# A change to a kernel

A Trainium2 kernel in raw Bass. Each change is traced through the code before it is run; then its result is given, and at the end why.

## The inputs

From the reference program:

~~~python
D_MODEL = 1024
BATCH = 1
SEQ = 1024
DEPTH = 1
DEC_BATCH = 1
DEC_SEQ = 32
PAST_LEN = 256
CHUNK = 64
HEAD_DIM = 64
H_A = 8
KV_A = 2
GROUP_A = H_A // KV_A
WINDOW = 128
WIN_CHUNKS = WINDOW // CHUNK
BAND = (WIN_CHUNKS + 1) * CHUNK
H_B = 8
SB_BLOCK = 128
N_BUCKETS = 32
MAX_DIST = 128
D_FF = ((8 * D_MODEL + 3 * 256 - 1) // (3 * 256)) * 256
W_QA = H_A * HEAD_DIM
W_KVA = KV_A * HEAD_DIM
W_B = H_B * HEAD_DIM
PROJ_SIZES = (W_QA, W_KVA, W_KVA, W_B, W_B, W_B, D_MODEL, D_MODEL)
PROJ_WIDTH = sum(PROJ_SIZES)
SCALE = 1.0 / math.sqrt(HEAD_DIM)
EPS = 1e-6
NEG = -1e30
kernel_name = 'hybrid_swa_sink_stickbreak_streaming_step'
_drawn_inputs = setup_inputs
def setup_inputs(seed: int = 0) -> dict:
    key = jax.random.key(seed)
    ks = jax.random.split(key, 20)
    f32 = jnp.float32
    nrm = lambda k, shape, s: jax.random.normal(k, shape, f32) * s
    gain = lambda k: 1.0 + nrm(k, (DEPTH, D_MODEL), 0.05)
    return {
        'x_prompt': nrm(ks[0], (BATCH, SEQ, D_MODEL), 1.0),
        'x_sample': nrm(ks[1], (DEC_BATCH, DEC_SEQ, D_MODEL), 1.0),
        'cache_swa_k': nrm(ks[2], (DEPTH, DEC_BATCH, WINDOW, KV_A, HEAD_DIM), 1.0),
        'cache_swa_v': nrm(ks[3], (DEPTH, DEC_BATCH, WINDOW, KV_A, HEAD_DIM), 1.0),
        'cache_sb_k': nrm(ks[4], (DEPTH, DEC_BATCH, PAST_LEN, H_B, HEAD_DIM), 1.0),
        'cache_sb_v': nrm(ks[5], (DEPTH, DEC_BATCH, PAST_LEN, H_B, HEAD_DIM), 1.0),
        'rel_bias': nrm(ks[6], (N_BUCKETS, H_A), 0.3),
        'attn_sink': nrm(ks[7], (DEPTH, H_A), 0.5),
        'norm_mix_pre': gain(ks[8]),
        'norm_mix_post': gain(ks[9]),
        'norm_ffn_pre': gain(ks[10]),
        'norm_ffn_post': gain(ks[11]),
        'w_in': nrm(ks[12], (DEPTH, D_MODEL, PROJ_WIDTH), D_MODEL ** -0.5),
        'w_branch_a': nrm(ks[13], (DEPTH, W_QA, D_MODEL), W_QA ** -0.5),
        'w_branch_b': nrm(ks[14], (DEPTH, W_B, D_MODEL), W_B ** -0.5),
        'w_out': nrm(ks[15], (DEPTH, D_MODEL, D_MODEL), D_MODEL ** -0.5),
        'w_gate_up': nrm(ks[16], (DEPTH, D_MODEL, 2 * D_FF), D_MODEL ** -0.5),
        'w_down': nrm(ks[17], (DEPTH, D_FF, D_MODEL), D_FF ** -0.5),
    }
def setup_inputs(seed=0):
    import zlib
    import numpy as np
    out = dict(_drawn_inputs(seed))
    spreads = {}
    factors = {'attn_sink': 64.0}
    for name, (base, spread) in spreads.items():
        noise = np.random.default_rng([zlib.crc32(name.encode()), seed]).standard_normal(out[name].shape)
        drawn = base * np.exp(spread * noise) if base else spread * noise
        out[name] = __import__('jax').numpy.asarray(drawn.astype(out[name].dtype))
    for name, factor in factors.items():
        out[name] = (out[name] * factor).astype(out[name].dtype)
    return out
~~~

## The kernel

This version passes the check below. Parts that the changes do not touch are left out, as marked.

~~~python
from contextlib import ExitStack
import math
import numpy as np
import concourse.bass as bass
from concourse import mybir
ACT = mybir.ActivationFunctionType
ALU = mybir.AluOpType
AX = mybir.AxisListType
F32 = mybir.dt.float32
F32R = mybir.dt.float32r
P = 128
D = 1024
# ... lines 13 to 29 left out
NBLK = SEQ // P
# ... lines 31 to 49 left out
def build(nc, x_prompt, x_sample, cache_swa_k, cache_swa_v, cache_sb_k, cache_sb_v, rel_bias, attn_sink,
# ... lines 51 to 64 left out
    with ExitStack() as outer:
# ... lines 66 to 91 left out
        with ExitStack() as ctx:
# ... lines 93 to 118 left out
            tb = [bank(ctx, f"a_tb{n}") for n in range(2)]
            ob = bank(ctx, "a_ob")
            tp = (*zb, *tb)
# ... lines 122 to 189 left out
            def _(sp):
# ... lines 191 to 194 left out
                def load_kv(g):
                    for half, at in enumerate((COL_KA + g * HD, COL_VA + g * HD)):
                        sp.dma_start(w_raw[:, 1, SLOT[2], :, half * HD:(half + 1) * HD], W[:, :, at:at + HD]
                                     ).then_inc(raw_loaded[SLOT[2]], 16)
                for t, r in enumerate(ROWS):
# ... lines 200 to 282 left out
            def _(act):
# ... lines 284 to 352 left out
                for g in range(KV_A):
# ... lines 354 to 368 left out
                    act.activation(kch[:, :], tb[1][:, 0:P], ACT.Copy).then_inc(kc_hi, 1)
                    sent = 0
                    for i in range(NT + 1):
# ... lines 372 to 376 left out
                        if i >= 1:
                            for t in range(2):
# ... lines 379 to 381 left out
                                src = tb[s % 2][:, :].rearrange("p (n t) -> p n t", t=P)
# ... lines 383 to 406 left out
            def _(pe):
# ... lines 408 to 445 left out
                for g in range(KV_A):
                    for j, c in order_of(g):
# ... lines 448 to 458 left out
                        for k in range(KT):
                            for n, (w, x) in enumerate(((w_hi, x_hi), (w_lo, x_hi), (w_hi, x_lo))):
# ... lines 461 to 471 left out
                    for n, blocks in enumerate((range(4), range(4, 8), range(8, 9))):
                        pe.wait_ge(wt_out, past(g * NSTEP)) if n < 2 else pe.wait_ge(tok_out, past(g * 4 + (n - 1)))
                        for m, i in enumerate(blocks):
                            last = pe.transpose(tb[n % 2][0:ROWS[i], m * P:(m + 1) * P], kvt[:, toks(i)], ident[:, :])
# ... lines 476 to 479 left out
                    pe.transpose(tb[1][:, 0:P], kc[:, :], ident[:, :]).then_inc(turned, 1)
                    pe.wait_ge(tok_out, past(g * 4 + 4))
                    pe.wait_ge(stack_lo, past(g * ST + ST))
                    for i in range(NT + 1):
# ... lines 484 to 501 left out
                        if i >= 1:
                            for t in range(2):
# ... lines 504 to 509 left out
                                for n, (col, w) in enumerate(parts(i - 1)):
                                    for a in range(2):
                                        last = pe.transpose(tb[s % 2][0:w, (2 * n + a) * P:(2 * n + a) * P + q],
# ... lines 513 to 515 left out
                        if i >= 1:
                            pe.wait_ge(o_out, past(g * NT + (i - 1)))
                            for t in range(2):
# ... lines 519 to 521 left out
                                for n, (col, w) in enumerate(ps):
# ... lines 523 to 532 left out
            def _(dve):
# ... lines 534 to 597 left out
                for g in range(KV_A):
# ... lines 599 to 602 left out
                    for n, blocks in enumerate((range(4), range(4, 8), range(8, 9))):
                        dve.wait_ge(turned, past(g * TURN + (n + 1)))
                        r, m = ROWS[blocks[0]], len(blocks)
                        dve.tensor_copy(kv[0:r, blocks[0]:blocks[0] + m, :],
                                        tb[n % 2][0:r, 0:m * P].rearrange("p (m f) -> p m f", f=P)).then_inc(tok_out, 1)
                    dve.wait_ge(kc_hi, past(g + 1))
                    dve.tensor_tensor(kcl[:, :], tb[1][:, 0:P], kch[:, :].bitcast(F32), ALU.subtract).then_inc(tok_out, 1)
# ... lines 610 to 651 left out
        def load_branches(sp, it, j):
            for b, w in enumerate((w_branch_a, w_branch_b)):
                sp.dma_start(m_raw[j][:, b * (KT // 2):(b + 1) * (KT // 2), :], w[0].rearrange("(k p) n -> p k n", p=P)
                             [:, :, bass.ds(it * (2 * P) + j * P, P)]).then_inc(m_raw_loaded[j], 16)
        with ExitStack() as ctx:
# ... lines 657 to 679 left out
            tb = [bank(ctx, f"b_tb{n}") for n in range(2)]
# ... lines 681 to 709 left out
            NW = 2 * sum(GROUPS)
# ... lines 711 to 789 left out
            def _(act):
# ... lines 791 to 824 left out
                def turned_weights(p, i, a, g):
                    q, b0 = ROWS[i], blocks_of(i)[4 * g:4 * g + 4]
                    act.wait_ge(turned, past(p * NG + NTOK + group(i, a, g) + 1))
                    src = tb[a][:, :].rearrange("p (m t) -> p m t", t=P)
# ... lines 829 to 836 left out
                def pair(p, final):
# ... lines 838 to 853 left out
                    for a in range(2):
                        act.wait_ge(turned, past(p * NG + a + 1))
                        act.activation(kch[:, a, :], tb[a][:, 0:PAST], ACT.Copy).then_inc(kc_hi, 1)
# ... lines 857 to 892 left out
            def _(pe):
                for mine in (gemm_done, turned, z_done, o_done):
                    pe.sem_inc(mine, CREDIT)
                def gemm(p, j, c):
                    for k in range(KT):
                        if j == 2 and c == 2 and k == 3:
                            tok_group(p, 4, range(8, 9))
                        for n, (w, x) in enumerate(((w_hi, x_hi), (w_lo, x_hi), (w_hi, x_lo))):
# ... lines 901 to 903 left out
                def tok_group(p, n, blocks):
                    pe.wait_ge(turned_out, past(p * NTOK + n - 1))
                    for m, i in enumerate(blocks):
                        last = pe.transpose(tb[n % 2][0:ROWS[i], m * P:(m + 1) * P], kvt[:, toks(i)], ident[:, :])
# ... lines 908 to 924 left out
                def turn(p, i, a, g):
# ... lines 926 to 934 left out
                    for m, (col, w) in enumerate(blocks_of(i)[4 * g:4 * g + 4]):
                        last = pe.transpose(tb[a][0:w, m * P:m * P + q], wgt[0:q, s % NS, col:col + w], ident[0:q, 0:q])
# ... lines 937 to 954 left out
                def pair(p):
# ... lines 956 to 962 left out
                    for a in range(2):
                        for b in range(CB):
                            last = pe.transpose(tb[a][:, b * P:(b + 1) * P], kc[:, a, b, :], ident[:, :])
# ... lines 966 to 978 left out
                    for i in range(NT + 1):
# ... lines 980 to 984 left out
                        for j, count in enumerate(FILL[i][0]):
# ... lines 986 to 1006 left out
                        if i >= 1:
                            pe.wait_ge(o_out, past(p * NT + (i - 1)))
                            for g in range(GROUPS[i - 1]):
                                pe.wait_ge(wgt_turned, past(p * NW + group(i - 1, 1, g) + 1))
                                for m, (col, w) in enumerate(b0[4 * g:4 * g + 4]):
# ... lines 1012 to 1021 left out
            def _(dve):
# ... lines 1023 to 1028 left out
                def tok_out(p, n, dst, blocks):
                    dve.wait_ge(turned, past(p * NG + n + 1))
                    r, m = ROWS[blocks[0]], len(blocks)
                    dve.tensor_copy(dst[0:r, blocks[0]:blocks[0] + m, :],
                                    tb[n % 2][0:r, 0:m * P].rearrange("p (m f) -> p m f", f=P)).then_inc(turned_out, 1)
                with dve.Fori(0, NIT) as p:
# ... lines 1035 to 1049 left out
                    for a in range(2):
                        dve.wait_ge(kc_hi, past(p * 2 + a + 1))
                        dve.tensor_tensor(kcl[:, a, :], tb[a][:, 0:PAST], kch[:, a, :].bitcast(F32), ALU.subtract).then_inc(turned_out, 1)
                    dve.wait_ge(kv_stored, past(p * 64))
                    for n, blocks in enumerate((range(4), range(4, 8), range(8, 9))):
# ... lines 1055 to 1058 left out
                    for n, blocks in enumerate((range(4), range(4, 8), range(8, 9))):
# ... lines 1060 to 1078 left out
        with ExitStack() as ctx:
# ... lines 1080 to 1087 left out
            NW = 7
# ... lines 1089 to 1141 left out
            tb = [bank(ctx, f"o_tb{n}") for n in range(2)]
            bg, bu, bm = yb
# ... lines 1144 to 1168 left out
            h_lo = sem("o_h_lo")
            raw_loaded = [sem(f"f_raw_loaded{n}") for n in range(2)]
            s_ready = sem("f_s_ready")
            x_sum = sem("f_x_sum")
            x_rounded = sem("f_x_rounded")
            x_rest = sem("f_x_rest")
# ... lines 1175 to 1179 left out
            v_added = sem("f_v_added")
# ... lines 1181 to 1226 left out
            def raw_w(e, part):
                return raw_unit(e)[:, int(part[1]) - 1, HALF * (int(part[0]) - 1):HALF * int(part[0])]
            def w_slot(m, part):
                if m == NW - 1:
                    return w_end[:, part, :, :]
                return (w_hi, w_lo)[part][:, m // 2, 4 * (m % 2):4 * (m % 2) + 4, :]
            def w_flat(m, part):
                return w_slot(m, part).rearrange("p k n -> p (k n)")
            def w_whole(m):
                whole = w_end_sum[:, 1, :, :] if m == NW - 1 else w_raw[:, 1, m // 2, 4 * (m % 2):4 * (m % 2) + 4, :]
                return whole.rearrange("p k n -> p (k n)")
            def left(m, part, k, c):
                if m == 0:
                    return (x_hi, x_lo)[part][:, 4 + k, t2(c)]
                if m == 1:
                    return (x_hi, x_lo)[part][:, k, t1(c)]
                return xpart(m - 2, part, c)[:, k, :]
            def xrow(n, part, c):
                if c == 0:
                    return 4 * n + 2 * part if n < 4 else 13 + 2 * part
                return 4 * n + 2 * part + 1 if n < 3 else 10 + 2 * n + part
            def rows_read(end):
                return max(2 * (n + 2) + 1 + c for n in range(5) for c in range(2) for part in range(2)
                           if xrow(n, part, c) * TOKENS < end)
            def xpart(n, part, c):
# ... lines 1252 to 1258 stand in the diff
                return u * UNIT + 2 * (m + 1) if not isinstance(u, int) or u else max(multiplied(0, m, c) for c in range(2))
            def unit(it, e):
                return it * 2 + e
            def row(r, c):
                return temps[:, r, t1(c)]
            V, UP, S1, S2 = range(4)
            S_DONE, ALL_ADDED = 10, 12
            def spot_added(i):
                return {3: 1, 2: 2, 1: S_DONE + 1, 0: ALL_ADDED}[i]
# ... lines 1268 to 1275 stand in the diff
            def need(engine, sem, count):
                if not isinstance(count, int) or count > 0:
                    engine.wait_ge(sem, count)
            FH = FT // 2
            PRODUCTS = ((5, ("22",), None), (0, ("12", "22"), ALU.subtract), (4, ("11", "22"), ALU.add), (3, ("21", "11"), ALU.subtract),
                        (2, ("21", "22"), ALU.add), (6, ("11",), None), (7, ("11", "12"), ALU.add))
            ACT_EVICTS = (2, 1, 0, 1, 0, 0, 0)
            DVE_EVICTS = (0, 1, 2, 1, 1, 2, 1)
            STEPS = len(PRODUCTS) * FH
            TOGETHER = (FH - 3,) * 6 + (FH - 4,)
            EVICT_AT = (0, 2, 3, 4)
            ROW_AT = (5 * FH + 7, 5 * FH + 9, 6 * FH, 6 * FH + 1, 6 * FH + 7)
            NRT = 4
            ORDER = (0, 1, 2, 3, NBLK, 4, 5, 6, 7)
            W_BEFORE = NW * FT
            W_AT = ("22", "12", "11", "21")
            CHUNKS = [(b, i, n) for b in range(4) for i, n in ((0, 4), (4, 4), (8, 3))]
            def w_place(b, i, n=1):
                at = b * FH + i
                return x_whole[1][:, at:at + n, 0:HALF] if at < 4 else wd_rest[:, at - 4:at - 4 + n, :]
            def w_piece(part, f):
                return w_place(W_AT.index(part), f)[:, 0, :]
            def w_chunk(part, f):
                return W_AT.index(part) * 3 + f // 4
            def w_landed(engine, n):
# ... lines 1301 to 1314 left out
            TBANK = (tb[0], tb[1], bm[0], bm[1], bg[0], bg[1], bu[0])
# ... lines 1316 to 1357 left out
            def _(sp):
# ... lines 1359 to 1489 left out
                for q in range(6, STEPS):
# ... lines 1491 to 1503 left out
                    if q in ROW_AT:
                        store_y(ROW_AT.index(q))
                        load_x1(ROW_AT.index(q) + 3)
# ... lines 1507 to 1512 left out
            def _(pool):
# ... lines 1514 to 1519 left out
                def merged(it, ahead):
                    for j in range(M_U):
# ... lines 1522 to 1529 left out
                        if ahead:
# ... lines 1531 to 1535 left out
                def w_add(it, e, m):
                    if m == 0:
                        pool.wait_ge(raw_loaded[e], it * 32 + 32)
                    need(pool, g_done, slot_free(unit(it, e) - 1, m) if unit_at(it, e) else 0)
                    a, b, op = W_SUMS[m]
                    pool.tensor_tensor(w_whole(m), raw_w(e, a), raw_w(e, b), op).then_inc(w_sum, 1)
# ... lines 1542 to 1545 left out
                def w_head(it, e):
                    w_add(it, e, 0)
                    w_add(it, e, 1)
                    w_low(it, e, 0)
                    w_add(it, e, 2)
                    for m in range(1, 5):
                        w_low(it, e, m)
                    w_add(it, e, 5)
                def w_parts(it, e):
                    w_head(it, e)
                    w_add(it, e, 6)
                    w_low(it, e, 5)
                    w_low(it, e, 6)
                for part, x in enumerate((x_hi, x_lo)):
# ... lines 1560 to 1565 left out
                def spot_add(i, done):
                    pool.wait_ge(y_done, done)
                    x21, x22 = (x_whole[n][:, 0:4, fcols(i + 4)] for n in range(2))
                    pool.tensor_tensor(x_whole[1][:, 4:8, fcols(i)], x21, x22, ALU.add).then_inc(s_ready, 1)
                pool.wait_ge(h_hi, 10)
                pool.wait_ge(h_lo, 10)
                spot_add(3, 6)
                spot_add(2, 7)
                k1, k2 = slice(0, 4), slice(4, KT)
                one, two = slice(0, TH), slice(TH, TOKENS)
                def of(x, ks, half):
                    return sample_of(x[:, ks, half])
                def s_of(ks, half):
                    return s_raw[:, ks, half * (DEC // 2):(half + 1) * (DEC // 2)].rearrange("p k (c s) -> p k c s", c=2)
                pool.tensor_copy(of(x_hi, k1, one), s_of(k1, 0)).then_inc(s_ready, 1)
                pool.tensor_copy(of(x_hi, k2, two), s_of(k2, 1)).then_inc(s_ready, 1)
                pool.tensor_tensor(of(x_whole[1], k2, one), s_of(k1, 1), s_of(k2, 1), ALU.add).then_inc(s_ready, 1)
                pool.tensor_tensor(of(x_whole[0], k2, one), s_of(k1, 0), s_of(k2, 0), ALU.add).then_inc(s_ready, 1)
                pool.tensor_tensor(of(x_whole[0], k1, two), s_of(k1, 0), s_of(k1, 1), ALU.subtract).then_inc(s_ready, 1)
                pool.tensor_tensor(of(x_whole[1], k1, two), s_of(k2, 1), s_of(k2, 0), ALU.subtract).then_inc(s_ready, 1)
                pool.wait_ge(s_ready, 4)
                pool.tensor_tensor(of(x_lo, k1, one), s_of(k1, 0), of(x_hi, k1, one).bitcast(F32), ALU.subtract).then_inc(s_ready, 1)
                pool.tensor_tensor(of(x_lo, k2, two), s_of(k2, 1), of(x_hi, k2, two).bitcast(F32), ALU.subtract).then_inc(s_ready, 1)
                spot_add(1, 8)
                pool.wait_ge(o_inverted, 2 * NBLK + 1)
# ... lines 1591 to 1602 stand in the diff
                for m in range(2, 5):
                    w_low(0, 1, m)
                w_add(0, 1, 5)
                w_add(0, 1, 6)
                w_low(0, 1, 5)
                w_low(0, 1, 6)
                w_parts(1, 0)
                with pool.Fori(1, NIT - 1) as it:
                    w_parts(it, 1)
                    w_parts(it + 1, 0)
                w_parts(NIT - 1, 1)
                pool.wait_ge(x_rest, len(X_AT))
                def added_weights(q):
                    (_, terms, op), f = PRODUCTS[q // FH], q % FH
                    if op is None:
                        return
                    for part in terms:
                        w_landed(pool, w_chunk(part, f))
                    if q >= 4:
                        pool.wait_ge(o_lo_done, KT + q - 3)
                    pool.tensor_tensor(w_added(q), w_piece(terms[0], f), w_piece(terms[1], f), op).then_inc(wd_sum, 1)
                for q in range(STEPS):
                    added_weights(q)
            @block.scalar
            def _(act):
                def w_round(it, e, m):
                    u = unit(it, e)
                    if m in W_SUMS:
                        act.wait_ge(w_sum, u * 5 + (list(W_SUMS).index(m) + 1))
# ... lines 1632 to 1637 left out
                def x_round(n, c):
                    if n == 0:
                        act.wait_ge(x_sum, c + 1)
                    elif n == 1:
                        act.wait_ge(s_ready, ALL_ADDED if c else S_DONE)
                    else:
                        act.wait_ge(h_lo, 2 * NT + 1 + (n != 3) + (n == 4) if c else 2 * (NBLK - 1))
# ... lines 1645 to 1660 left out
                def gate_2(it, e, c):
                    u = unit(it, e)
                    act.wait_ge(g_done, multiplied(u, 3, c))
                    need(act, a_step, (u - 1) * 10 + 3 + c)
                    act.activation(row(S2, c), bg[c][:, 0:CH], ACT.Sigmoid).then_inc(sig_ready, 1)
# ... lines 1666 to 1673 left out
                def down_round(q):
                    (_, terms, op), f = PRODUCTS[q // FH], q % FH
                    if q >= 4:
                        stepped(act, q - 4)
                    else:
                        act.wait_ge(g_done, UNIT * (FT - 1) + 4)
                    act.wait_ge(a_loaded[q % 4], 16 * (q // 4 + 1))
                    act.activation(a_part(q, 0), a_raw(q), ACT.Copy).then_inc(a_rounded, 1)
                    if op:
                        act.wait_ge(wd_sum, sums_before(q + 1))
                    else:
                        w_landed(act, w_chunk(terms[0], f))
                    act.activation(wd(q, 0), whole(q), ACT.Copy).then_inc(w_rounded, 1)
                def evict(p, r):
                    outs = outs_of(p, r)[len(outs_of(p, r)) - ACT_EVICTS[p]:]
                    for (i, half), sign in outs:
                        act.wait_ge(dn_done, NRT * p + r + 1)
                        act.activation(y_half(i, half), out_bank(p, r)[:, :], ACT.Copy, scale=float(sign)).then_inc(act_evicted, 1)
                def sample_out():
                    act.wait_ge(y_done, NT + 2)
                    act.wait_ge(s_stored, 48 * NIT)
                    act.wait_ge(a_stored, 32 * NIT)
                    for n, dst in enumerate((y_dec(0), s_spare(0), s_spare(1))):
                        act.activation(dst, SBANK[(n + 1) * DEC:(n + 2) * DEC, :], ACT.Copy).then_inc(y_joined, 1)
                def keep_sample(it, e):
# ... lines 1699 to 1715 stand in the diff
                        for q in range(3):
                            down_round(q)
                    for c in range(2):
                        copy_up(it, e, c)
                    if ahead:
                        w_round(*nxt, 4)
                        w_round(*nxt, 5)
                    for c in range(2):
                        gate_1(it, e, c)
                def square(i, half):
                    r, o, n = ROWS[i], ORDER.index(i), SQUARES.index((i, half))
                    if n == 0:
                        act.wait_ge(s_stored, 48 * NIT)
                    else:
                        act.wait_ge(o_squared, 3 * NT + n)
                    half_ready(act, i, half)
                    act.activation(squares[0:r, :], mixed(i, half), ACT.Square, accum_out=stat[0:r, o, half:half + 1]).then_inc(o_squared, 1)
                def root(i):
                    r, o = ROWS[i], ORDER.index(i)
                    act.wait_ge(added, NT + o + 1)
                    act.activation(stat[0:r, o, 3:4], stat[0:r, o, 2:3], ACT.Sqrt, bias=epst[0:r, 0:1],
                                   scale=1.0 / D).then_inc(o_rooted, 1)
                def out_hi(k):
                    if k in (0, 4):
                        act.wait_ge(m_y_done, past(M_UC * M_NIT - (k == 0)))
# ... lines 1741 to 1752 left out
                def merged(it, ahead):
                    for j in range(M_U):
                        for c in range(NCH):
                            r = j * NCH + c
                            if not ahead and r == M_UC - 1:
                                for k in range(4):
                                    out_hi(k)
                            act.wait_ge(summed, past(it * M_UC + (r + 1)))
                            act.activation(x_hi[:, bass.ds(it * M_U + j, 1), chunk(c)].rearrange("p o t -> p (o t)"),
                                           mrg[:, r % 2, :], ACT.Copy).then_inc(part_hi, 1)
                        if ahead:
                            m_hi(it + 1, j)
                            gates(it + 1, j)
                act.wait_ge(*b_units_split)
                act.wait_ge(*b_out)
                for k in range(2, KT):
                    act.activation(o_hi[:, k, chunk(1)], ot[:, k, chunk(1)], ACT.Copy).then_inc(o_hi_ready, 1)
                m_hi(0, 1)
                for k in range(KT):
                    act.activation(o_hi[:, k, chunk(2)], ot[:, k, chunk(2)], ACT.Copy).then_inc(o_hi_ready, 1)
                for j in range(M_U):
                    gates(0, j)
                with act.Fori(0, M_NIT - 1) as it:
                    merged(it, True)
                merged(M_NIT - 1, False)
                for k in range(4, KT):
# ... lines 1779 to 1785 stand in the diff
                        if i == NBLK:
                            act.activation(s_raw[:, ks, :], turn, ACT.Copy).then_inc(h_hi, 1)
                        elif half == i // 4:
                            act.activation(x_hi[:, ks, fcols(i)], turn, ACT.Copy).then_inc(h_hi, 1)
                        else:
                            act.activation(x_whole[0][:, ks, fcols(i)], turn, ACT.Copy).then_inc(h_hi, 1)
                def square_mix(t, half):
                    r = ROWS[TILES[t]]
                    act.wait_ge(y_done, t + 1 + (t == NBLK and half)) if t != SAMPLE else act.wait_ge(y_joined, 4)
                    act.activation(junk[0:r, half * HALF:(half + 1) * HALF], mix(t, half), ACT.Square,
                                   accum_out=o_stat[0:r, t, half:half + 1]).then_inc(o_squared, 1)
                def root_mix(t):
                    r = ROWS[TILES[t]]
                    act.wait_ge(added, t + 1)
                    act.activation(o_stat[0:r, t, 3:4], o_stat[0:r, t, 2:3], ACT.Sqrt, bias=epst[0:r, 0:1],
                                   scale=1.0 / D).then_inc(o_rooted, 1)
                def measure_x1(t):
                    r = ROWS[TILES[t]]
                    act.wait_ge(x1_ready, t + 1)
                    act.wait_ge(o_squared, 3 * t + 2)
                    act.activation(junk[0:r, :], x1[0:r, t % 2, :], ACT.Square,
                                   accum_out=o_stat[0:r, t, 5:6]).then_inc(o_squared, 1)
                    act.wait_ge(o_squared, 3 * t + 3)
                    act.activation(o_stat[0:r, t, 6:7], o_stat[0:r, t, 5:6], ACT.Sqrt, bias=epst[0:r, 0:1],
                                   scale=1.0 / D).then_inc(o_rooted, 1)
# ... lines 1811 to 1817 left out
                        turn_copies(t - 1)
                    if t == NBLK - 1:
                        x_round(1, 0)
                    measure_x1(t)
                    if t in (2, 3, 4):
                        act.wait_ge(o_lo_done, KT)
                        for m in range(2 * t - 4, 2 * t - 2):
                            w_round(0, 0, m)
                x_round(0, 0)
                square_mix(NBLK, 0)
                x_round(2, 0)
                square_mix(NBLK, 1)
                root_mix(NBLK)
                turn_copies(NBLK - 1)
                x_round(4, 0)
                act.wait_ge(mix_normed, NT)
                copy_v_chunk(0, 0, 0)
                measure_x1(NBLK)
                copy_v_chunk(0, 0, 1)
                x_round(1, 1)
                x_round(3, 0)
                act.wait_ge(xn_ready, NT)
                gate_2(0, 0, 0)
                turn_copies(NBLK)
                w_round(0, 0, NW - 1)
# ... lines 1843 to 1852 stand in the diff
                for c in range(2):
                    gate_1(0, 0, c)
# ... lines 1855 to 1861 stand in the diff
                step(NIT - 1, 0, True)
                step(NIT - 1, 1, False)
                for q in range(3, STEPS):
                    down_round(q)
                    p, f = divmod(q, FH)
                    if q == 4:
                        keep_sample(NIT - 1, 1)
                    if p and f in EVICT_AT:
                        evict(p - 1, EVICT_AT.index(f))
                    if p == 2 and 3 <= f < 7:
                        square(f - 3, 1)
                    if p == 5 and f in (1, 3, 4, 5):
                        square((1, 3, 4, 5).index(f), 0)
                    if p == 5 and f in (2, 4, 5, 6):
                        root((2, 4, 5, 6).index(f))
                    if p == 5 and f == 7:
                        sample_out()
                    if p == 5 and f in (8, 9):
                        square(NBLK, f - 8)
                    if p == 5 and f == 10:
                        root(NBLK)
                    if p == 6 and f in (1, 3, 4, 5):
                        square(NRT + (1, 3, 4, 5).index(f), 0)
                for i in range(NRT, NBLK):
                    square(i, 1)
                    root(i)
            @block.tensor
            def _(pe):
# ... lines 1890 to 1895 left out
                BANK = (bg, bu, bm, bg, bu, bg, bu)
                def product(it, e, m, c):
# ... lines 1898 to 1901 left out
                    if first and m == 0:
                        pe.wait_ge(h_lo, 10)
                        pe.wait_ge(s_ready, S_DONE)
                    elif first and m == 1:
                        pe.wait_ge(h_lo, 2 * NT if c else 2 * (NBLK - 1))
                    if first and m >= 2:
                        pe.wait_ge(x_rest, X_AT.index((m - 2, c)) + 1)
# ... lines 1909 to 1914 left out
                    elif m == 2:
                        need(pe, v_added, (u - 1) * 4 + 3 + c)
                    elif m == 3:
                        pe.wait_ge(v_copied, u * 2 + (1 + c))
                    elif m == 4:
                        pe.wait_ge(v_added, u * 4 + (1 + c))
# ... lines 1921 to 1924 left out
                    for k in range(4):
                        for n, (w, x) in enumerate(((0, 0), (1, 0), (0, 1))):
# ... lines 1927 to 1929 left out
                def step(it, e, ms=range(NW)):
                    for m in ms:
                        for c in range(2):
                            product(it, e, m, c)
                def down(q, r):
# ... lines 1935 to 1938 left out
                    if f == 0:
                        if i in (2, 3):
                            pe.wait_ge(v_added, 4 * FT)
# ... lines 1942 to 1948 left out
                    for j, (a, w) in enumerate(((0, 0), (0, 1), (1, 0))):
# ... lines 1950 to 1969 left out
                for it in range(M_NIT):
                    for j in range(M_U):
                        pe.wait_ge(m_lo_done, past(it * M_U + (j + 1)))
                        for c in range(NCH):
                            pe.wait_ge(y_free, it * M_UC + (j * NCH + c + 1))
                            for y, ks in ((m_ya[c], range(HT)), (m_yb[c], range(HT, KT))):
                                for k in ks:
                                    if j == 0:
                                        pe.wait_ge(o_lo_ready, c * KT + k + 1)
                                    for n, (w, x) in enumerate(((w_hi, o_hi), (w_lo, o_hi), (w_hi, o_lo))):
# ... lines 1980 to 1982 left out
                def out_product(t, k, half):
                    hi, lo = (wo_half(k, part, half) for part in range(2))
                    for n, (x, w) in enumerate(((x_hi, hi), (x_hi, lo), (x_lo, hi))):
# ... lines 1986 to 1988 left out
                def turn_half(t, half):
                    r = ROWS[TILES[t]]
                    for m in range(4):
                        k = 4 * half + m
                        last = pe.transpose(turn_bank(t, half)[:, m * P:m * P + r], xn[0:r, t % 2, k * P:(k + 1) * P],
                                            ident[0:r, 0:r])
                    last.then_inc(turned, 1)
                def turn(t):
                    pe.wait_ge(xn_ready, t + 1)
                    if t >= 1:
                        pe.wait_ge(h_lo, 2 * t)
                        pe.wait_ge(h_hi, 2 * t)
                    for half in range(2):
                        turn_half(t, half)
# ... lines 2003 to 2006 left out
                        pe.wait_ge(y_free, M_UC * M_NIT + t + 1)
                    if t == SAMPLE:
                        pe.wait_ge(o_sample_ready, 2)
                    for k in range(KT):
                        pe.wait_ge(o_lo_done, k + 1)
                        if t == 0:
                            pe.wait_ge(part_lo, past(NCH * (k + 1)))
                        if t in (2, 3) and k == 4:
                            turn(t - 2)
                        for half in range(2):
                            if t == SAMPLE:
                                last = sample_matmuls(yb[t % 3][half], xs_parts[:, k, :], wo_half(k, 0, half), wo_half(k, 1, half),
                                                      k == 0, k == KT - 1)
                            else:
                                last = out_product(t, k, half)
                    last.then_inc(y_done, 1)
                    if t >= 3:
                        turn(t - 1)
                pe.wait_ge(mix_normed, NBLK - 2)
                for half in range(2):
                    for k in range(KT):
                        last = out_product(NBLK, k, half)
                    last.then_inc(y_done, 1)
                turn(NBLK - 1)
                for m, c in FIRST_ORDER[:6]:
# ... lines 2032 to 2041 stand in the diff
                with pe.Fori(1, NIT - 1) as it:
                    for e in range(2):
                        step(it, e)
                for e in range(2):
                    step(NIT - 1, e)
                for p in range(len(PRODUCTS)):
                    for f in range(TOGETHER[p]):
                        for r in range(NRT):
                            down(p * FH + f, r)
                    for r in range(NRT):
                        for f in range(TOGETHER[p], FH):
                            down(p * FH + f, r)
                    if p == 4:
                        sample()
            @block.vector
            def _(dve):
                for mine in (summed,):
                    dve.sem_inc(mine, CREDIT)
                dve.sem_inc(y_free, NCH)
                for c in range(NCH):
                    for k in range(KT):
                        dve.wait_ge(o_hi_ready, c * KT + k + 1)
                        dve.tensor_tensor(o_lo[:, k, chunk(c)], ot[:, k, chunk(c)], o_hi[:, k, chunk(c)].bitcast(F32),
                                          ALU.subtract).then_inc(o_lo_ready, 1)
                def out_lo(k):
                    dve.wait_ge(o_hi_done, k + 1)
                    dve.tensor_tensor(wo_row(k, 1), halves(o_raw[k % NR]), wo_row(k, 0).bitcast(F32), ALU.subtract).then_inc(o_lo_done, 1)
                def merged(it, ahead):
                    for j in range(M_U):
                        dve.wait_ge(gate_ready, past(it * M_U + (j + 1)))
                        for c in range(NCH):
                            r = j * NCH + c
                            if not ahead and r == M_UC - 1:
# ... lines 2075 to 2083 left out
                def x_low(n, c):
                    dve.wait_ge(x_rounded, ROUND_AT.index((n, c)) + 1)
                    dve.tensor_tensor(xpart(n, 1, c), xsum(n, c), xpart(n, 0, c).bitcast(F32), ALU.subtract).then_inc(x_rest, 1)
                def xs(c):
                    dve.wait_ge(s_ready, ALL_ADDED if c else S_DONE)
                    dve.wait_ge(y_done, NT)
                    dve.wait_ge(h_lo, 2 * NT + 1 if c else 2 * (NBLK - 1))
                    if c:
                        dve.wait_ge(y_done, NT + 1)
                    dve.tensor_tensor(xsum(0, c), xspot(1, c), xspot(3, c), ALU.add).then_inc(x_sum, 1)
# ... lines 2094 to 2099 left out
                def turns(half):
                    return tb[half][:, :].rearrange("p (k t) -> p k t", t=P)
                def plain_low(t):
# ... lines 2103 to 2106 left out
                    dve.tensor_tensor(x_lo[:, ks, fcols(i)], turns(plain), x_hi[:, ks, fcols(i)].bitcast(F32),
                                      ALU.subtract).then_inc(h_lo, 1)
                def spots_of(i):
                    return (x_whole[n][:, 0:4, fcols(i + 4)] for n in range(2))
                def left_spot(t):
# ... lines 2112 to 2115 left out
                    if t == NBLK:
                        last.then_inc(h_lo, 1)
                def right_spots(t):
                    i = TILES[t]
                    _, x22 = spots_of(i)
                    x12 = x_whole[0][:, 4:8, fcols(i)]
                    last = dve.tensor_tensor(x12, turns(0), x12, ALU.add)
                    if t >= NBLK - 1:
                        last.then_inc(h_lo, 1)
                    dve.tensor_tensor(x22, x22, turn_bank(t, 1)[:, :].rearrange("p (k t) -> p k t", t=P), ALU.subtract).then_inc(h_lo, 1)
                def parts(t):
                    i = TILES[t]
                    if i == NBLK:
                        dve.wait_ge(h_hi, 2 * t + 2)
                        dve.sem_inc(h_lo, 2)
                        return
                    plain_low(t)
                    if i >= 4:
                        dve.tensor_copy(x_whole[1][:, 0:4, fcols(i)], turns(1)).then_inc(h_lo, 1)
                    else:
                        dve.wait_ge(h_lo, 10)
                        left_spot(t)
                        right_spots(t)
# ... lines 2139 to 2181 left out
                x_low(1, 0)
                x_low(0, 0)
                mixed_in(NBLK)
                x_low(2, 0)
                def v_add(it, e, c, m):
# ... lines 2187 to 2190 left out
                    else:
                        dve.wait_ge(v_added, u * 4 + (1 + c))
                    dve.tensor_tensor(row(V, c), BANK[m][c][:, 0:CH], row(V, c), ALU.add).then_inc(v_added, 1)
                def silu_2(it, e, c):
                    dve.wait_ge(sig_ready, unit(it, e) * 4 + (1 + c))
                    dve.tensor_tensor(row(S2, c), bg[c][:, 0:CH], row(S2, c), ALU.mult).then_inc(silu_ready, 1)
                BANK = {1: bu, 2: bm}
                def finish(it, e):
# ... lines 2199 to 2202 left out
                    for c in range(2):
                        dve.wait_ge(g_done, multiplied(u, 5, c))
                        dve.wait_ge(v_added, u * 4 + (3 + c))
# ... lines 2206 to 2237 left out
                def step(it, e, last=False):
                    if e:
                        first_sum(it)
                    else:
                        two_sums(it - 1)
                    for c in range(2):
                        v_add(it, e, c, 1)
                    if not e:
                        last_sums(it - 1)
                    for c in range(2):
                        v_add(it, e, c, 2)
                    for c in range(2):
                        silu_2(it, e, c)
                    if last:
                        for q in range(3):
                            act_low(q)
                            low(q)
                    finish(it, e)
                    if last:
                        two_sums(it)
                        last_sums(it)
# ... lines 2259 to 2276 left out
                def weigh(i, half):
                    r, n = ROWS[i], WEIGHS.index((i, half))
                    if n == 0:
                        dve.wait_ge(gains_loaded, 64)
                    half_ready(dve, i, half)
                    if weighed(i, half) is mixed(i, half) or not (half and NRT <= i < NBLK):
                        dve.wait_ge(o_squared, 3 * NT + n + 1)
                    dve.tensor_tensor(weighed(i, half)[0:r, :], mixed(i, half)[0:r, :], post(half)[0:r, :], ALU.mult).then_inc(mix_normed, 1)
                def add(i):
                    r, o = ROWS[i], ORDER.index(i)
                    for half in range(2):
                        dve.wait_ge(o_squared, 3 * NT + SQUARES.index((i, half)) + 1)
                    dve.tensor_tensor(stat[0:r, o, 2:3], stat[0:r, o, 0:1], stat[0:r, o, 1:2], ALU.add).then_inc(added, 1)
                def scale(i):
                    r, o = ROWS[i], ORDER.index(i)
                    dve.wait_ge(o_rooted, 2 * NT + o + 1)
                    dve.reciprocal(stat[0:r, o, 4:5], stat[0:r, o, 3:4]).then_inc(o_inverted, 1)
                    dve.wait_ge(o_inverted, 2 * NT + o + 1)
                    dve.wait_ge(x1_loaded[o % 3], 16 * (o // 3 + 1))
                    for half in range(2):
                        dve.wait_ge(mix_normed, NT + WEIGHS.index((i, half)) + 1)
                        dve.scalar_tensor_tensor(weighed(i, half)[0:r, :], weighed(i, half)[0:r, :], stat[0:r, o, 4:5],
                                                 x1_back[0:r, o % 3, half * HALF:(half + 1) * HALF], ALU.mult, ALU.add).then_inc(y_ready, 1)
                v_add(0, 0, 0, 1)
                normed_out(NBLK)
                plain_low(NBLK - 1)
                left_spot(NBLK - 1)
# ... lines 2304 to 2323 stand in the diff
                with dve.Fori(1, NIT - 1) as it:
                    for e in range(2):
                        step(it, e)
                step(NIT - 1, 0)
                step(NIT - 1, 1, True)
                for q in range(3, STEPS):
                    act_low(q)
                    low(q)
                    p, f = divmod(q, FH)
                    if p and f in EVICT_AT:
                        evict(p - 1, EVICT_AT.index(f))
                    if p == 2 and 4 <= f < 8:
                        weigh(f - 4, 1)
                    if p == 5 and f in (2, 4, 5, 6):
                        scale((2, 4, 5, 6).index(f))
                    if p == 5 and f in (1, 3, 4, 5):
                        weigh((1, 3, 4, 5).index(f), 0)
                        add((1, 3, 4, 5).index(f))
                    if p == 5 and f == 7:
                        sample_join()
                    if p == 5 and f == 9:
                        weigh(NBLK, 0)
                        weigh(NBLK, 1)
                        add(NBLK)
                    if p == 6 and f == 0:
                        scale(NBLK)
                    if p == 6 and f in (1, 3, 4, 5):
                        weigh(NRT + (1, 3, 4, 5).index(f), 0)
# ... lines 2352 to 2362 left out
    half, exact = N_BUCKETS // 2, N_BUCKETS // 4
# ... lines 2364 to 2374 left out
def kernel(**inputs):
# ... lines 2376 to 2381 left out
    args += [nc.dram_tensor(f"out_{i}_dram", shape, F32, kind="ExternalOutput").ap() for i, shape in enumerate(_OUTS)]
# ... lines 2383 to 2385 left out
~~~

## The check

Each version is built for the chip and then run in the instruction-level simulator with its race detector on. The run must end, and the outputs must be finite and agree with the reference within bounds. A version can fail by a data race, a semaphore race, a deadlock, NaN or inf, wrong values, a read of memory that it has not written, or a refusal by the build. The simulator fills memory that was never written with NaN and refuses most reads of bytes that still belong to an earlier tile.

## Change 1, to the kernel above

~~~diff
--- before.py
+++ after.py
@@ -1252,7 +1252,7 @@
                 return xc[:, xrow(n, part, c), :].rearrange("p (k t) -> p k t", t=CH)
             def xsum(n, c):
                 return xspot(n, c) if n else x_sum_rows[:, xrow(0, 1, c), :].rearrange("p (k t) -> p k t", t=CH)
-            FIRST_ORDER = ((0, 0), (0, 1), (1, 0), (2, 0), (3, 0), (4, 0), (3, 1), (1, 1), (6, 0), (2, 1), (5, 0), (4, 1), (5, 1), (6, 1))
+            FIRST_ORDER = ((0, 0), (0, 1), (1, 0), (2, 0), (3, 0), (4, 0), (3, 1), (1, 1), (5, 0), (2, 1), (6, 0), (4, 1), (5, 1), (6, 1))
             def multiplied(u, m, c):
                 return u * UNIT + 2 * m + 1 + c if not isinstance(u, int) or u else FIRST_ORDER.index((m, c)) + 1
             def slot_free(u, m):
@@ -1268,8 +1268,8 @@
             def af(e, half, c):
                 return x_whole[1][:, 2 * e + half, t2(c)]
             def turn_bank(t, half):
-                return bm[1] if t == NBLK and half else tb[half]
-            X_AT = ((1, 0), (0, 0), (2, 0), (1, 1), (4, 0), (0, 1), (3, 0), (2, 1), (3, 1), (4, 1))
+                return tb[half]
+            X_AT = ((1, 0), (0, 0), (2, 0), (1, 1), (3, 0), (0, 1), (4, 0), (2, 1), (3, 1), (4, 1))
             ROUND_AT = ((1, 0), (0, 0), (2, 0), (4, 0), (1, 1), (3, 0), (0, 1), (2, 1), (3, 1), (4, 1))
             def unit_at(it, e):
                 return not isinstance(it, int) or unit(it, e) > 0
@@ -1591,12 +1591,12 @@
                 spot_add(0, NT + 1)
                 pool.wait_ge(xn_ready, NT)
                 w_add(0, 0, 6)
+                pool.wait_ge(x_rest, X_AT.index((1, 1)) + 1)
+                w_add(0, 1, 0)
+                pool.wait_ge(x_rest, X_AT.index((0, 1)) + 1)
                 w_low(0, 0, 6)
-                pool.wait_ge(x_sum, 2)
-                w_add(0, 1, 0)
-                pool.wait_ge(v_added, 3)
+                pool.wait_ge(x_rest, len(X_AT))
                 w_low(0, 1, 0)
-                pool.wait_ge(x_rest, len(X_AT))
                 w_add(0, 1, 1)
                 w_low(0, 1, 1)
                 w_add(0, 1, 2)
@@ -1699,17 +1699,21 @@
                     act.wait_ge(a_step, unit(it, e) * 10 + 10)
                     act.activation(s_act[:, e, bass.ds(it, 1), :].rearrange("p o (h c s) -> p (o h) c s", h=2, c=2),
                                    sample_of(x_whole[1][:, 2 * e:2 * e + 2, TH:TOKENS]), ACT.Copy).then_inc(s_kept, 1)
-                def step(it, e, ahead, head=True):
+                def step(it, e, ahead, head=True, sigmoids_first=False):
                     nxt = (it, 1) if e == 0 else (it + 1, 0)
                     if head:
                         copy_v(it, e)
                         w_round(it, e, 6)
                     keep_sample(*((it, 0) if e else (it - 1, 1)))
+                    if sigmoids_first:
+                        for c in range(2):
+                            gate_2(it, e, c)
                     if ahead:
                         for m in range(3):
                             w_round(*nxt, m)
-                    for c in range(2):
-                        gate_2(it, e, c)
+                    if not sigmoids_first:
+                        for c in range(2):
+                            gate_2(it, e, c)
                     if ahead:
                         w_round(*nxt, 3)
                     else:
@@ -1779,7 +1783,7 @@
                     out_hi(k)
                 def turn_copies(t):
                     i = TILES[t]
-                    for n, half in enumerate((1, 0) if t == NBLK else (0, 1)):
+                    for n, half in enumerate((0, 1)):
                         act.wait_ge(turned, 2 * t + n + 1)
                         ks = slice(4 * half, 4 * half + 4)
                         turn = turn_bank(t, half)[:, :].rearrange("p (k t) -> p k t", t=P)[:, :, 0:ROWS[i]]
@@ -1843,10 +1847,10 @@
                 copy_up(0, 0, 0)
                 x_round(0, 1)
                 w_round(0, 1, 0)
+                gate_2(0, 0, 1)
                 x_round(2, 1)
                 x_round(3, 1)
                 x_round(4, 1)
-                gate_2(0, 0, 1)
                 copy_up(0, 0, 1)
                 for m in range(1, 5):
                     w_round(0, 1, m)
@@ -1855,7 +1859,7 @@
                 copy_v(0, 1)
                 for m in range(5, NW):
                     w_round(0, 1, m)
-                step(0, 1, True, False)
+                step(0, 1, True, False, True)
                 with act.Fori(1, NIT - 1) as it:
                     for e in range(2):
                         step(it, e, True)
@@ -2032,10 +2036,11 @@
                     product(0, 0, m, c)
                 pe.wait_ge(xn_ready, NT)
                 pe.wait_ge(mix_normed, NT)
-                turn_half(NBLK, 1)
                 pe.wait_ge(h_lo, 2 * NBLK)
                 pe.wait_ge(h_hi, 2 * NBLK)
                 turn_half(NBLK, 0)
+                pe.wait_ge(h_lo, 2 * NBLK + 1)
+                turn_half(NBLK, 1)
                 for m, c in FIRST_ORDER[6:]:
                     product(0, 0, m, c)
                 step(0, 1)
@@ -2304,20 +2309,20 @@
                 right_spots(NBLK - 1)
                 x_low(1, 1)
                 plain_low(NBLK)
-                x_low(4, 0)
                 left_spot(NBLK)
                 xs(1)
-                right_spots(NBLK)
+                x_low(3, 0)
                 silu_2(0, 0, 0)
                 x_low(0, 1)
+                right_spots(NBLK)
                 v_add(0, 0, 1, 1)
-                x_low(3, 0)
+                x_low(4, 0)
+                x_low(2, 1)
+                x_low(3, 1)
+                silu_2(0, 0, 1)
+                x_low(4, 1)
                 v_add(0, 0, 0, 2)
-                x_low(2, 1)
                 v_add(0, 0, 1, 2)
-                x_low(3, 1)
-                x_low(4, 1)
-                silu_2(0, 0, 1)
                 dve.wait_ge(x_rest, len(X_AT))
                 finish(0, 0)
                 step(0, 1)
~~~

### Trace

1. Hunks in order.
   - FIRST_ORDER swaps (6,0) and (5,0), moving their `g_done` counts.
   - `turn_bank(8,1)` moves from bm[1] to tb[1]. X_AT swaps (3,0) and (4,0).
   - Pool: three waits around `w_add(0,1,0)`, `w_low(0,0,6)` and `w_low(0,1,0)` now use `x_rest`.
   - ACT: `step` gains `sigmoids_first`; `turn_copies(8)` goes half 0 then half 1; `gate_2(0,0,1)` moves earlier; `step(0,1)` passes the flag.
   - PE: turn 8 goes half 0, then `h_lo` 17, then half 1.
   - DVE: x_low, right_spots, v_add and silu are reordered.

2. Does FIRST_ORDER still match PE's issue order? PE runs FIRST_ORDER[:6], then the turns, then FIRST_ORDER[6:], all from the one tuple. `multiplied` indexes the same tuple: (3,0)=5, (4,0)=6, (3,1)=7, (1,1)=8, (5,0)=9, (2,1)=10, (6,0)=11, (4,1)=12, (5,1)=13, (6,1)=14. Users ask through `multiplied`, and `slot_free` takes a max over c, so m=5 gives 13 and m=6 gives 14. The counts follow the move.

3. Does X_AT match DVE's order? DVE issues x_low (1,0), (0,0), (2,0), (1,1), (3,0), (0,1), (4,0), (2,1), (3,1), (4,1). That is the new X_AT entry for entry. ACT's x_round order is (1,0), (0,0), (2,0), (4,0), (1,1), (3,0), (0,1), (2,1), (3,1), (4,1), equal to the unchanged ROUND_AT. PE therefore waits `x_rest` 4 for (3,1), 5 for (5,0), 6 for (2,1), 7 for (6,0), then 8, 9 and 10.

4. Could tb[1] be overwritten while turn 7 is still read from it? The sample tile and the other tiles give two `h_lo` each, so t=0..6 end at 14. For t=7, `plain_low` gives 15. `right_spots(7)` gives 16 on the x12 add, which reads `turns(0)`, and 17 on the x22 subtract, which reads tb[1]. PE waits 16 and `h_hi` 16 before half 0, then `pe.wait_ge(h_lo, 2 * NBLK + 1)` = 17 before half 1. ACT's two copies of turn 7 are `h_hi` 15 and 16. The VectorE queue is strict FIFO, so `left_spot(7)` is behind neither count. Both banks are free when written.

5. Do the turn 8 readers see the new order? `turned` becomes 17 for half 0 and 18 for half 1; ACT waits `2 * t + n + 1` with n over (0, 1), which pairs correctly. The wait inside `plain_low` is on left-out lines. In the earlier order half 0 was the second copy, `h_hi` 18, so a correct x_lo needed 18 there; with 18 both copies are finished under the new order too, and DVE does not read tb[1] beside ACT. For i<4 the plain half is 0 and `right_spots` reads half 1 through `turn_bank`, hence tb[1].

6. bm[1] loses its transpose. Its next writer is (2,1), on BANK[2]=bm. The last output product (t=8, 8%3=2) used bm, with readers square_mix(8) and mixed_in(8). PE executes `pe.wait_ge(mix_normed, NT)` before FIRST_ORDER[6:], and that count comes after root_mix(8), so both readers are done.

7. Does moving `right_spots(8)` starve any reader? `h_lo` after plain_low(8) is 18, left_spot(8) 19, right_spots(8) 20 and 21. `xs(1)` waits 19, satisfied by its own queue. x_round(2,1) waits 20, (3,1) waits 19, (4,1) waits 21. x_low(2,1) and x_low(4,1) wait on `x_rounded` 8 and 10 and stand after right_spots in the queue. No value is read before it is formed.

8. Could the four queues lock? A hand run, from DVE x_low(1,1):
   - ACT has x_round(1,1) and (3,0) done, then gate_2(0,0,0) needs `g_done` 5, inside PE's first six. turn_copies(8) needs PE's two turns, which need `h_lo` 17 from right_spots(7), ahead of everything.
   - DVE goes on: plain_low, left_spot, xs(1), giving x_sum 2; x_low(3,0); silu with sig_ready 1; x_low(0,1) needs x_rounded 7.
   - ACT reaches x_round(0,1) after w_round(0,0,6), `w_sum` 5, which Pool gives before its first x_rest wait, and copy_up(0,0,0), `g_done` 6.
   - DVE: right_spots, then v_add(0,0,1,1) on `g_done` 8. PE's (3,1) needs x_rest 4 and v_copied 2; (1,1) needs `h_lo` 18. Both are available.

9. Second part of that run. ACT's w_round(0,1,0) needs `w_sum` 6: Pool's w_add(0,1,0) follows x_rest 4, raw_loaded and `g_done` 2. gate_2(0,0,1) needs `g_done` 7. x_round(2,1), (3,1), (4,1) then run, so DVE gets to x_rest 10 with sig_ready 2 for silu. PE's (6,0) needs w_low(0,0,6), which Pool issues at x_rest 6. copy_up(0,0,1) needs 12: (4,1) waits x_rest 8 and v_added 2. v_add(0,0,1,2) needs 10. Pool's x_rest 10 does not depend on anything after it: w_round(0,1,1) stands behind x_round(4,1). No cycle.

10. Which orderings did Pool's dropped waits carry? `x_sum` 2 before w_add(0,1,0) becomes x_rest 4, which can be earlier. The add writes `w_raw[:, 1, 0, 0:4, :]`, a slot already rewritten by w_add(0,0,0). Among its old readers are w_low(0,0,0), on Pool itself, and w_round(0,0,0), finished before PE could raise `g_done` to 2. `v_added` 3 before w_low(0,1,0) becomes x_rest 10, by which v_add(0,0,1,1) has seen `g_done` 8; slot 0 of w_lo was last read by products 1 and 2.

11. w_low(0,0,6) only moves later relative to `xn_ready`. The sequence of w_add and of w_low is otherwise unchanged, so their counted thresholds hold.

12. `sigmoids_first` in `step(0, 1, ...)` puts gate_2(0,1,c) before w_round(1,0,0..2). gate_2 needs `g_done` of unit 1, m=3. PE needs, among other things, weights (0,1,0..3), all rounded earlier on ACT; v_copied from `copy_v(0, 1)`; and v_added 3 and 4 already raised. Unit 2's weights are not needed for it, so the delayed roundings hold nothing that gates it. S2 keeps its `a_step` wait of 3+c.

13. Weighing. Order tables agree with the queues, each reused bank has a count behind its last reader, and the hand run ends. The riskiest access is the transpose into tb[1] beside the x22 subtract, closed by `pe.wait_ge(h_lo, 2 * NBLK + 1)`. What remains is aliasing on left-out lines under the loosened Pool wait. A pass is forecast.

Verdict before the run: it passes the check (chance of passing: 84 in 100).

### Result

The version passed the check. It also gave the right result on a Trainium2 chip.

## Why change 1 passed

A near version failed with a data race:

~~~text
PsumBankConflict: PSUM bank conflict (core 0): PE WRITE(o_tb1) and the earlier DVE READ(o_tb1) both use PSUM bank 7, partitions 0-31, and nothing orders them: the earlier instruction is DVE instruction #847 and engine PE is only synchronized with DVE instructions through #846.
Prior Instruction I-13348 : DVE TensorTensor out=[dt.float32@x_whole1_set+656:[[8448, 128], [1056, 4], [1, 128]]] in=[dt.float32@x_whole1_set+656:[[8448, 128], [1056, 4], [1, 128]], dt.float32@o_tb1_set:[[512, 128], [1, 512]]] op=AluOpType.subtract  update:S[o_h_lo]++1
[cut]
~~~

From that version to this one:

~~~diff
--- before.py
+++ after.py
@@ -2039,6 +2039,7 @@
                 pe.wait_ge(h_lo, 2 * NBLK)
                 pe.wait_ge(h_hi, 2 * NBLK)
-                for half in range(2):
-                    turn_half(NBLK, half)
+                turn_half(NBLK, 0)
+                pe.wait_ge(h_lo, 2 * NBLK + 1)
+                turn_half(NBLK, 1)
                 for m, c in FIRST_ORDER[6:]:
                     product(0, 0, m, c)
~~~

The place most easily broken is `turn_bank`, which now returns `tb[half]` for every tile. PE's transpose of half 1 of the last tile therefore writes tb[1], which `right_spots(NBLK - 1)` reads through `turn_bank(t, 1)`.

Tiles 0 to 6 leave `h_lo` at 14. `plain_low(NBLK - 1)` makes 15, the x12 add 16 and the x22 subtract, the reader of tb[1], 17. The wait `pe.wait_ge(h_lo, 2 * NBLK)` asks only for 16, enough for tb[0]. `pe.wait_ge(h_lo, 2 * NBLK + 1)` asks for 17 and orders the write behind the subtract.

The near version lacks that line. Its message names exactly this pair: PE WRITE(o_tb1) against DVE READ(o_tb1), a subtract that updates `o_h_lo`, with PE synchronized through #846 and the reader #847. One missing count is that one instruction.

The deciding rule is in the Trainium skill's PSUM page and in the message: two engines on one bank and quadrant must be ordered. In the passing kernel before the change, half 1 of this tile went to bm[1], so 16 sufficed.

The moved X_AT and FIRST_ORDER entries agree with the DVE and PE queues, and the swapped `turn_copies` order matches `turned` 17 and 18.

The trace in hindsight. Step 4 decided it: it counted `h_lo` to 17 on the x22 subtract and named the wait for 17, and step 13 called this the riskiest access; the near run bears that out.

Step 5 (the wait in `plain_low`), step 6 (the readers of bm), the `copy_up` counts in steps 8 and 9 and the buffer placement in step 10 rested partly on left-out lines. The simulator pass shows that the loosened Pool waits and the new queue orders raised no race or deadlock there. The correct chip result is one run that also agrees.

To carry over. When a transpose is redirected into a PSUM bank that another engine still reads, count the semaphore to the last read of that bank and check that the writer's wait reaches that count; a wait one short does not cover that read.
